# A change to a kernel

A Trainium2 kernel in Tile. Each change is traced through the code before it is run; then its result is given, and at the end why.

## The inputs

From the reference program:

~~~python
D_MODEL = 1024
BATCH = 1
SEQ = 128
DEPTH = 2
DEC_BATCH = 1
DEC_SEQ = 512
PAST_LEN = 128
GRID_W = 64
FNET_GROUPS = 4
FNET_GDIM = 64
FNET_WIDTH = FNET_GROUPS * FNET_GDIM
RET_HEADS = 6
RET_DK = 64
RET_DV = 64
HG_HEADS = 6
HG_DK = 64
HG_DV = 64
RET_WIDTH = RET_HEADS * RET_DV
HG_WIDTH = HG_HEADS * HG_DV
MIX_WIDTH = FNET_WIDTH + RET_WIDTH + HG_WIDTH
IN_SIZES = (FNET_WIDTH,
            RET_HEADS * RET_DK, RET_HEADS * RET_DK, RET_WIDTH, RET_WIDTH,
            HG_HEADS * HG_DK, HG_HEADS * HG_DK, HG_HEADS * HG_DK, HG_WIDTH, HG_WIDTH)
IN_WIDTH = sum(IN_SIZES)
D_FF = -(-(8 * D_MODEL) // (3 * 256)) * 256
CHUNK = 64
ROPE_BASE = 10000.0
LN_EPS = 1e-5
N_MOD = 6
ALPHA = (2 * DEPTH) ** 0.25
BETA = (8 * DEPTH) ** -0.25
kernel_name = "hybrid_fnet_retnet_hgrn2_diffusion_step"
_drawn_inputs = setup_inputs
def setup_inputs(seed: int = 0) -> dict:
    key = jax.random.key(seed)
    ks = jax.random.split(key, 17)
    f32 = jnp.float32
    def nrm(k, shape, s):
        return s * jax.random.normal(k, shape, f32)
    base_decay = np.log(-np.log(1.0 - 2.0 ** (-5.0 - np.arange(RET_HEADS))))
    return {
        "x_prompt": nrm(ks[0], (BATCH, SEQ, D_MODEL), 1.0),
        "x_sample": nrm(ks[1], (DEC_BATCH, DEC_SEQ, D_MODEL), 1.0),
        "c": nrm(ks[2], (DEC_BATCH, D_MODEL), 1.0),
        "state_ret": nrm(ks[3], (DEC_BATCH, DEPTH, 2, RET_HEADS, RET_DK, RET_DV), 0.5),
        "state_hgrn": nrm(ks[4], (DEC_BATCH, DEPTH, 2, HG_HEADS, HG_DK, HG_DV), 0.5),
        "c_ctx": nrm(ks[5], (D_MODEL,), 1.0),
        "w_mod": nrm(ks[6], (DEPTH, D_MODEL, N_MOD * D_MODEL), 0.5 * D_MODEL ** -0.5),
        "b_mod": nrm(ks[7], (DEPTH, N_MOD * D_MODEL), 0.02),
        "w_in": nrm(ks[8], (DEPTH, D_MODEL, IN_WIDTH), D_MODEL ** -0.5),
        "w_out": nrm(ks[9], (DEPTH, MIX_WIDTH, D_MODEL), BETA * MIX_WIDTH ** -0.5),
        "ret_log_decay": jnp.asarray(base_decay, f32) + nrm(ks[10], (DEPTH, 2, RET_HEADS), 0.05),
        "hg_lower_bound": nrm(ks[11], (2, DEPTH, HG_HEADS * HG_DK), 1.0),
        "ln_g": 1.0 + nrm(ks[12], (DEPTH, 2, D_MODEL), 0.02),
        "ln_b": nrm(ks[13], (DEPTH, 2, D_MODEL), 0.02),
        "w_gate": nrm(ks[14], (DEPTH, D_MODEL, D_FF), D_MODEL ** -0.5),
        "w_up": nrm(ks[15], (DEPTH, D_MODEL, D_FF), D_MODEL ** -0.5),
        "w_down": nrm(ks[16], (DEPTH, D_FF, D_MODEL), BETA * D_FF ** -0.5),
    }
def setup_inputs(seed=0):
    import zlib
    import numpy as np
    out = dict(_drawn_inputs(seed))
    spreads = {}
    factors = {'state_ret': 7.103, 'state_hgrn': 169.257}
    for name, (base, spread) in spreads.items():
        noise = np.random.default_rng([zlib.crc32(name.encode()), seed]).standard_normal(out[name].shape)
        drawn = base * np.exp(spread * noise) if base else spread * noise
        out[name] = __import__('jax').numpy.asarray(drawn.astype(out[name].dtype))
    for name, factor in factors.items():
        out[name] = (out[name] * factor).astype(out[name].dtype)
    return out
~~~

## The kernel

This version passes the check below. Parts that the changes do not touch are left out, as marked.

~~~python
from collections import deque
from contextlib import ExitStack
import concourse.bass as bass
import concourse.tile as tile
from concourse import mybir
from concourse._compat import with_exitstack
F32 = mybir.dt.float32
F32R = mybir.dt.float32r
BF16 = mybir.dt.bfloat16
U8 = mybir.dt.uint8
AF = mybir.ActivationFunctionType
ALU = mybir.AluOpType
L = 2
D = 1024
T = 640
NK = 8
NFF = 22
GROUPS = (((0, 4), (4, 4), (8, 4), (12, 4), (16, 6)), ((0, 4), (4, 4), (8, 4), (12, 4), (16, 6)))
ALPHA = float((2 * L) ** 0.25)
EPS = 1e-5
P = dict(pf=(0,), hf=0, hf4=2, vr0=1.0, vr=3.0, ew=5, lm=0, beg=12.0, dve=7.9, pace0=2.8, pace1=2.4, pace2=3.0, r=6.5, b=6.5, lev=2.4, v=6.1, hn=2.9, mixm=6.0, co=3.5, rco=4.0, rcs=3.0, norm=3.0)
HALVES = ((0, 256), (256, 384))
HH = (slice(0, 512), slice(512, 1024))
SWAP16 = [i ^ 16 for i in range(32)]
def pick(t2, p0, p1, off, dims):
    b = t2[p0:p1, 0:1]
    return bass.AP(b.tensor, b.offset + off, [list(list(b.ap)[0])] + [list(d) for d in dims])
class Slots:
    def __init__(self):
        self.rings, self.idle, self.held, self.size, self.n = {}, {}, {}, {}, 0
    def add(self, pool, kind, size, n, own=False):
        for i in range(n):
            self.rings[self.n] = (pool.ring(size, name=f"{kind}_{i}"), own)
            self.idle.setdefault(kind, deque()).append((self.n, self.n))
            self.n += 1
        self.size[kind] = size // 4
    def drop(self, *kinds):
        for kind in kinds:
            self.idle[kind] = deque(e for e in self.idle[kind] if not self.rings[e[1]][1])
    def lasting(self, kind):
        return [e for e in self.idle[kind] if not self.rings[e[1]][1]]
    def move(self, kind, to):
        e = self.lasting(kind)[0]
        self.idle[kind].remove(e)
        self.idle.setdefault(to, deque()).append(e)
        self.size[to] = self.size[kind]
    def view(self, kind, i, name, shape, dt):
        t = self.rings[i][0].tile([128, self.size[kind]], dt, name=name)
        n = 1
        for d in shape[1:]:
            n *= d
        v = t[:, 0:n]
        if len(shape) > 2:
            ax = "abcd"[:len(shape) - 1]
            v = v.rearrange(f"p ({' '.join(ax)}) -> p {' '.join(ax)}", **dict(zip(ax, shape[1:])))
        self.held[id(v)] = (kind, i, v)
        return v
    def get(self, kind, name, shape, dt=F32):
        assert self.idle[kind], f"no {kind} for {name}: {[n for n in self.names(kind)]}"
        return self.view(kind, self.idle[kind].popleft()[1], name, shape, dt)
    def names(self, kind):
        return [str(v.tensor.name) for k, i, v in self.held.values() if k == kind]
    def again(self, t, name, shape, dt=F32):
        kind, i, _ = self.held.pop(id(t))
        return self.view(kind, i, name, shape, dt)
    def rot(self, kind, name, shape, dt=F32):
        i = self.idle[kind].popleft()[1]
        self.idle[kind].append((self.n, i))
        v = self.view(kind, i, name, shape, dt)
        del self.held[id(v)]
        return v
    def free(self, *tiles):
        for t in tiles:
            kind, i, _ = self.held.pop(id(t))
            self.n += 1
            self.idle[kind].append((self.n, i))
    def oldest(self, kinds):
        return min((k for k in kinds if self.idle.get(k)), key=lambda k: self.idle[k][0])
    def can(self, **need):
        return all(sum(len(self.idle.get(c, ())) for c in (("wh", "vh") if k == "W" else (k,))) >= (n() if callable(n) else n)
                   for k, n in need.items())
class Order:
    def __init__(self):
        self.now = 0.0
        self.threads = []
    def pe(self, us):
        self.now += us
    def start(self, gen):
        self.threads.append([gen, 0.0, None])
# ... lines 90 to 103 left out
    def due(self, most=6):
        while most > 0 and self.step():
            most -= 1
    def finish(self):
        while self.threads:
            if not self.step():
                t = [th[1] for th in self.threads if th[1] > self.now]
                assert t, "threads wait for each other"
                self.now = min(t)
class Kernel:
    def __init__(self, ctx, tc, a, outs):
        self.tc, self.nc, self.a, self.outs = tc, tc.nc, a, outs
        nc = tc.nc
        PS = bass.MemoryType.PSUM
        self.const = ctx.enter_context(tc.tile_pool(name="const", bufs=1))
        self.wp = ctx.enter_context(tc.tile_pool(name="wp", bufs=1))
        self.actp = ctx.enter_context(tc.tile_pool(name="actp", bufs=1))
        self.psp = ctx.enter_context(tc.tile_pool(name="psp", bufs=8, space=PS))
        dram = ctx.enter_context(tc.tile_pool(name="dram", bufs=1, space=bass.MemoryType.DRAM))
# ... lines 123 to 129 left out
        self.xd = dram.tile([T, D], F32, name="xd")
        self.gd = dram.tile([L, 2, 2, D], F32, name="gd")
        c = self.const
        def load(name, shape, eng=nc.gpsimd):
            t = c.tile(list(shape), F32, name=name)
            eng.dma_start(t, a[name])
            return t
# ... lines 137 to 139 left out
        self.bonesr = c.tile([128, 128], F32R, name="bonesr")
# ... lines 141 to 146 left out
        self.mhalf = c.tile([128, 1], F32, name="mhalf")
        nc.vector.memset(self.mhalf, -0.5)
        self.epsc = c.tile([128, 1], F32, name="epsc")
        nc.vector.memset(self.epsc, EPS)
        self.jb = c.tile([128, 512], BF16, name="jb")
        self.modV = c.tile([128, L, 6, 2, NK], F32, name="modV")
        self.vT = c.tile([128, 32], F32, name="vT")
    def ps(self, name):
        return self.psp.tile([128, 512], F32, tag="ps", name=name, bufs=8)
    def ax(self, name, dt=F32R):
        return self.get("ax", name, (128, T), dt)
    def hts(self, name):
        return [self.actp.tile([128, NK, T], F32R, tag=f"hT{i}", name=f"{name}{i}", bufs=1) for i in range(2)]
    def split(self, raw, hi, lo, eng=None):
        self.nc.scalar.copy(hi, raw)
        (eng or self.nc.vector).tensor_tensor(lo, raw, hi.bitcast(F32), ALU.subtract)
    def loadw(self, src, kind=None, eng=None):
        kind = kind or self.mem.oldest(("wh", "vh"))[0]
        raw = self.mem.rot("wr", "wraw", (128, 1024))
        self.nc.sync.dma_start(raw, src)
        hi, lo = self.get(kind + "h", "whi", (128, 1024), F32R), self.get(kind + "l", "wlo", (128, 1024), F32R)
        self.split(raw, hi, lo, eng)
        return hi, lo
    def mm3(self, out, lh, ll, rh, rl, first, last):
        mm = self.nc.tensor.matmul
        mm(out, lh, rh, start=first, stop=False)
        mm(out, lh, rl, start=False, stop=False)
        mm(out, ll, rh, start=False, stop=last)
    def fm_half(self, w, hT, h, name):
        ps = self.ps(name)
        c0, n = HALVES[h]
        for k in range(NK):
            ks = slice(k * 128, (k + 1) * 128)
            self.mm3(ps[:, :n], w[0][:, ks], w[1][:, ks], hT[0][:, k, c0:c0 + n], hT[1][:, k, c0:c0 + n],
                     k == 0, k == NK - 1)
        return ps
    def silu_c(self, rp):
        nc = self.nc
        cvec = self.cvec
        cs = rp.tile([128, NK, 32], F32, name="cs")
        nc.vector.memset(cs, 0.0)
        csg = rp.tile([128, NK, 2], F32, name="csg")
        nc.scalar.activation(out=csg, in_=cvec, func=AF.Sigmoid)
        nc.vector.tensor_tensor(cs[:, :, 0:2], csg, cvec, ALU.mult)
        return cs
    def modulation0_k(self, ps, cs, wm, k):
        for j in range(4):
            c0 = 512 * (k % 2) + 128 * j
            self.nc.tensor.matmul(ps[32 * j:32 * j + 32, 0:128], cs[:, k, :], wm[:, c0:c0 + 128],
                                  start=(k == 0), stop=(k == NK - 1), tile_position=(0, 32 * j))
    def modulation0_rows(self, rp, ps):
        rows = rp.tile([128, 128], F32, tag="mrows", name="mrows", bufs=2)
        self.nc.vector.tensor_copy(rows, ps[:, 0:128])
        return rows
    def modulation0(self, rows, q):
        nc = self.nc
        pt = self.ps("modpt")
        nc.tensor.transpose(pt[:, 0:128], rows, self.ident)
        ks = slice(2 * q, 2 * q + 2)
        for w in range(2):
            src = pt[:, 0:128].rearrange("p (w b s) -> p w s b", w=2, b=2)[:, w, 0:2, :]
            nc.vector.tensor_tensor(self.modV[:, 0, w, :, ks], src,
                                    self.bmf[:, 0, w, ks].unsqueeze(1).to_broadcast([128, 2, 2]), ALU.add)
        v = self.modV[:, 0, 1, :, ks]
        nc.vector.tensor_scalar(v, v, 1.0, None, ALU.add)
    def modulation(self, l, which, pace, dve):
# ... lines 213 to 218 left out
        acc = self.const.tile([128, 6, 2, 2, NK], F32, name="acc", tag="acc", bufs=1)
        ahead, tails = deque(), deque()
        def load(h, n, k):
            wt = again(wts.popleft(), "wm", (128, 512))
            wts.append(wt)
            r0 = (which[n] * NK + k) * 128
            keep(nc.sync.dma_start(wt, self.a["w_modT"][l, r0:r0 + 128, h * 512:(h + 1) * 512]))
            ahead.append((h, n, k, wt))
        def finish_tails(left):
            while len(tails) > left:
                t, d = tails.popleft()
                keep(nc.scalar.activation(out=t, in_=t, func=AF.Copy, accum_out=d))
        for h in range(2):
            for s in range(2):
                csb[s] = again(csb[s], "csb", (128, 512))
                nc.sync.dma_start(csb[s], self.a["crow"][s, h * 512:(h + 1) * 512].unsqueeze(0).to_broadcast([128, 512]))
                if dve:
                    j = again(wts.popleft(), "junk", (128, 512))
# ... lines 237 to 259 left out
        for n, w in enumerate(which):
            v = self.modV[:, l, w] if w not in (2, 5) else acc[:, n, 0]
            nc.vector.tensor_tensor(v, acc[:, n, 0], acc[:, n, 1], ALU.add)
            nc.vector.tensor_tensor(v, v, self.bmf[:, l, w].unsqueeze(1).to_broadcast([128, 2, NK]), ALU.add)
            if w in (1, 4):
                nc.vector.tensor_scalar(v, v, 1.0, None, ALU.add)
# ... lines 266 to 272 left out
    def ln_rs(self, sp, st):
        nc = self.nc
        ag = sp.tile([128, 2], F32, tag="bnag", name="bnag", bufs=2)
        nc.vector.bn_aggr(ag, st)
        ve = sp.tile([128, 1], F32, tag="bnve", name="bnve", bufs=2)
        nc.gpsimd.tensor_scalar(ve, ag[:, 1:2], EPS, None, ALU.add)
        rs = sp.tile([128, 1], F32, tag="bnrs", name="bnrs", bufs=2)
        nc.gpsimd.tensor_tensor(rs, ve, self.mhalf, ALU.pow)
        return ag, rs
    def ln_scale(self, sp, st):
        ag, rs = self.ln_rs(sp, st)
        nm = sp.tile([128, 1], F32, tag="bnnm", name="bnnm", bufs=2)
        self.nc.vector.tensor_scalar(nm, ag[:, 0:1], rs, -1.0, ALU.mult, ALU.mult)
        return rs, nm
    def stats(self, sp):
        return sp.tile([128, 2, 6], F32, tag="bnst", name="bnst", bufs=4)
    def norm(self, sp, x, st):
        nc = self.nc
        rs, nm = self.ln_scale(sp, st)
        xn = sp.tile([128, D], F32, tag="y", name="xn", bufs=2)
        for h in range(2):
            nc.scalar.activation(out=xn[:, HH[h]], in_=x[:, HH[h]], func=AF.Identity, scale=rs, bias=nm)
        return xn
    def norm_T(self, sp, l, which, t, xn, hT, fast, parts=((0, 4), (4, 4))):
        nc = self.nc
        s = 1 if t == 4 else 0
        for k0, n in parts:
            pt = self.ps("lnT")
            for kk in range(n):
                k = k0 + kk
                nc.tensor.transpose(pt[:, kk * 128:(kk + 1) * 128], xn[:, k * 128:(k + 1) * 128], self.ident)
            hf = sp.tile([128, n, 128], F32, tag="hf", name="hf", bufs=2)
            for kk in range(n):
# ... lines 306 to 312 left out
            hs = hT[0][:, k0:k0 + n, t * 128:(t + 1) * 128]
            nc.scalar.copy(hs, hf)
            (nc.vector if fast else nc.gpsimd).tensor_tensor(hT[1][:, k0:k0 + n, t * 128:(t + 1) * 128], hf,
                                                             hs.bitcast(F32), ALU.subtract)
    def unit(self, fn, needs=(), us=2.6, mem=None):
        self.units.append((fn, tuple(needs), us, mem or {}))
    def have(self, *keys):
        return all(self.at.get(k, 1e18) <= self.o.now for k in keys)
    def mark(self, key, us=0.0):
        self.at[key] = self.o.now + us
    def run_units(self, ahead=6):
        o = self.o
        while self.units:
            o.due()
            for i, (fn, needs, us, mem) in enumerate(self.units[:ahead]):
                if self.have(*needs) and self.can(**mem):
                    del self.units[i]
                    fn()
                    o.pe(us)
                    break
            else:
# ... lines 334 to 336 left out
    def tm_weights(self, l, g):
        return [self.loadw(self.a["w_tm"][l, g, j]) for j in range(2)]
    def tm_part(self, ps, t, ws, hT, half):
        for k in range(4 * half, 4 * half + 4):
            wh, wl = ws[half]
            ks = slice((k % 4) * 256, (k % 4 + 1) * 256)
            ts = slice(t * 128, (t + 1) * 128)
            self.mm3(ps[:, 0:256], hT[0][:, k, ts], hT[1][:, k, ts], wh[:, ks], wl[:, ks], k == 0, k == NK - 1)
    def tm_unit(self, l, g, t, ws, hT):
        ps = self.ps("tps")
        for half in range(2):
            self.tm_part(ps, t, ws, hT, half)
        if g == 3:
            self.mark(("V", l, g, t), P["v"])
            self.nc.scalar.copy(self.Us[:, t, :] if t < 4 else self.Up, ps[:, 0:256])
        else:
            self.tm_out(l, g, t, ps, 2)
    def tm_out(self, l, g, t, ps, n):
        self.mark(("V", l, g, t), P["v"])
        for j in range(n):
            i = 2 * g + j
            dst = (self.VH[i] if i < 3 else self.VR[i - 3])[:, t, :]
            (self.nc.scalar.copy if j % 2 else self.nc.vector.tensor_copy)(dst, ps[:, j * 128:(j + 1) * 128])
    def tm_part0(self, ps, t, w, hT, q):
        ts = slice(t * 128, (t + 1) * 128)
        for k in (2 * q, 2 * q + 1):
            ks = slice((k % 2) * 512, (k % 2 + 1) * 512)
            self.mm3(ps, hT[0][:, k, ts], hT[1][:, k, ts], w[0][:, ks], w[1][:, ks], k == 0, k == NK - 1)
    def v_tiles(self, names):
        return [self.get("ax", n, (128, 5, 128)) for n in names]
    def tm_units(self, l, g, hT, needs=()):
        ws = {}
        def one(t):
            if g not in ws:
                ws[g] = self.tm_weights(l, g)
            self.tm_unit(l, g, t, ws[g], hT)
            if t == 4:
                for w in ws[g]:
                    self.free(*w)
        for t in range(5):
            self.unit(lambda t=t: one(t), [("hT", l, t)] + list(needs), 2.6, {"W": 2} if t == 0 else None)
    def mixers(self, l, hT, mp):
        nc, a, o = self.nc, self.a, self.o
        self.mp = mp
        wa = a["w_fm"][l]
        mem = self.mem
        mem.add(mp, "m4", 4096, 4, True)
        mem.add(mp, "m3", 3072, 6, True)
        mem.add(mp, "m2", 2048, 8, True)
        self.raws, self.mix = [None] * 6, [None] * NK
        mskf = self.m4("mskf", (128, 7, 128))
        nc.sync.dma_start(mskf, a["masks"])
        self.msk = mp.tile([128, 7, 128], U8, name="msk")
        nc.vector.tensor_copy(self.msk, mskf)
        self.free(mskf)
        self.forget_bounds(l)
        self.PF, self.PK = self.m3("PF", (128, 2, 3, 128)), self.m3("PK", (128, 2, 3, 128))
        self.Pq = self.m2("Pq", (128, 3, 128))
        self.Us, self.Up = self.m4("Us", (128, 4, 256)), self.m2("Up", (128, 256))
        self.hg = {}
        w = {}
        def half(i, h, name, us):
            if h == 0:
                w[i] = self.loadw(wa[i])
            ps = self.fm_half(w[i], hT, h, name)
            if h:
                self.free(*w[i])
            return ps
        hn = [[("hT", l, 0), ("hT", l, 1)], [("hT", l, 2), ("hT", l, 3), ("hT", l, 4)]]
        def b_unit(c, i, h):
            ps = half(3 * c + i, h, f"p{i}", 0)
            if i == 0 and h == 0:
                self.hg[c] = (self.m4("F", (128, 2, 512)), self.m4("K", (128, 2, 512)), self.m2("q"))
            F, K, q = self.hg[c]
            cols = slice(h * 256, (h + 1) * 256)
            if i < 2:
                parts = [(ps[:, 0:256], F[:, 1 - i, cols], K[:, i, cols])]
                if h:
                    parts.append((ps[:, 256:384], self.PF[:, 1 - i, c, :], self.PK[:, i, c, :]))
                for src, f, k in parts:
                    nc.scalar.activation(out=f, in_=src, func=AF.Sigmoid)
# ... lines 418 to 424 left out
            else:
                for src, d in [(ps[:, 0:256], q[:, cols])] + ([(ps[:, 256:384], self.Pq[:, c, :])] if h else []):
                    nc.scalar.activation(out=d, in_=src, func=AF.Sigmoid)
                    nc.vector.tensor_tensor(d, d, src, ALU.mult)
# ... lines 429 to 468 left out
        def add(fn, n, *args, needs=(), mem=({}, {})):
            def run(h):
                fn(*args, h)
                self.mark(("u", l, fn, *args, h))
            first = []
            if n > 1 and args != (0, 0):
                c, i = args
                first = [("u", l, fn, c, i - 1, 1) if i else ("u", l, fn, c - 1, n - 1, 1)]
            for h in range(2):
                self.unit(lambda h=h: run(h), hn[h] + list(needs) + (first if h == 0 else [("u", l, fn, *args, 0)]),
                          2.6 if h == 0 else 3.9, dict(mem[h], W=1) if h == 0 else mem[h])
# ... lines 480 to 492 left out
        def early_weights():
            for n, k in enumerate(self.korder):
                i = max(0, n - 2)
                yield lambda: ("u", l, e_unit, min(P["ew"] + i, 5), 0) in self.at and self.can(W=2 if n < 7 else 1)
                self.wo[k] = self.loadw(a["w_out"][l, k * 128:(k + 1) * 128, :])
        def more_room():
            yield lambda: self.have(("Hdone",), ("Rdone",), ("Fdone",))
            for _ in range(4):
                yield lambda: len(mem.lasting("m4")) >= 2
                mem.move("m4", "vh")
                mem.move("m4", "vl")
# ... lines 504 to 518 left out
    def m4(self, name, shape=(128, 1024), dt=F32):
        return self.get("m4", name, shape, dt)
    def m3(self, name, shape=(128, 768), dt=F32):
        return self.get("m3", name, shape, dt)
    def m2(self, name, shape=(128, 512), dt=F32):
        return self.get("m2", name, shape, dt)
    def forget_bounds(self, l):
        nc, mp, hlb = self.nc, self.mp, self.hlb
        if l == 0:
            return
        mxv = mp.tile([128, 2, 3], F32, name="mxv")
        nc.vector.tensor_tensor(mxv, hlb[:, :, 0, :], hlb[:, :, 1, :], ALU.max)
        ex = mp.tile([128, 2, 2, 3], F32, name="ex")
        for d in range(2):
            nc.vector.tensor_tensor(ex[:, :, d, :], hlb[:, :, d, :], mxv, ALU.subtract)
        nc.scalar.activation(out=ex, in_=ex, func=AF.Exp)
        sm = mp.tile([128, 2, 3], F32, name="sm")
        nc.vector.tensor_tensor(sm, ex[:, :, 0, :], ex[:, :, 1, :], ALU.add)
        nc.vector.reciprocal(sm, sm)
        for d in range(2):
            nc.vector.tensor_tensor(ex[:, :, d, :], ex[:, :, d, :], sm, ALU.mult)
        self.lb = mp.tile([128, 2, 3], F32, name="lbv")
        nc.vector.tensor_tensor(self.lb, ex[:, :, 0, :], ex[:, :, 1, :], ALU.add)
        nc.vector.tensor_tensor(self.lb, self.lb, ex[:, :, 0, :], ALU.subtract)
        self.om = mp.tile([128, 2, 3], F32, name="om")
        nc.vector.tensor_scalar(self.om, self.lb, -1.0, 1.0, ALU.mult, ALU.add)
    def decay_rates(self):
        nc, c = self.nc, self.const
        ea = c.tile([128, L, 2, 6], F32, name="ea")
        nc.scalar.activation(out=ea, in_=self.lda, func=AF.Exp)
        nc.vector.tensor_scalar(ea, ea, -1.0, None, ALU.mult)
        ec = c.tile([128, L, 3, 2], F32, name="ec")
        nc.scalar.activation(out=ec, in_=self.ldc, func=AF.Exp)
        nc.vector.tensor_scalar(ec, ec, -1.0, None, ALU.mult)
        gam = c.tile([128, L, 3, 2], F32, name="gam")
        nc.scalar.activation(out=gam, in_=ec, func=AF.Exp, scale=128.0)
        zt = c.tile([128, L, 2, 6], F32, name="zt")
# ... lines 556 to 559 left out
    def decays(self, l):
        nc, mp, a = self.nc, self.mp, self.a
        rt = self.m2("rt", (128, 4, 128))
        nc.sync.dma_start(rt, a["rtab"])
# ... lines 564 to 570 left out
        DT = self.DT = self.m3("DT", (128, 6, 128))
# ... lines 572 to 574 left out
        nc.scalar.activation(out=DT, in_=DT, func=AF.Exp)
        nc.vector.tensor_tensor(DT, DT, self.ident.unsqueeze(1).to_broadcast([128, 6, 128]), ALU.add)
        self.free(rt)
    def cross_states(self, l, kind, ct, KT, Tsc, V, S):
        nc, a = self.nc, self.a
        pu = self.ps("U")[:, 0:384].rearrange("p (d n v) -> p d n v", d=2, n=3)
        for n in range(3):
            for d in range(2):
                tt, cc = (4, n) if ct is None else ((n if d == 0 else n + 1), ct)
                for hh in range(2):
                    hs = slice(64 * hh, 64 * hh + 64)
                    nc.tensor.matmul(pu[hs, d, n, :], KT[:, d, n, hs], V[cc][:, tt, hs], start=True, stop=True)
        self.o.pe(1.35)
        self.free(KT)
        if ct is None:
            fs = self.m2("fs", (128, 2, 3, 64))
            nc.scalar.copy(fs, pu)
            for hh in range(2):
                for d in range(2):
# ... lines 594 to 602 left out
    def new_states(self, l, kind, ct):
        S = self.m4("S", (128, 2, 4, 64))
        for hh in range(2):
            hs = slice(64 * hh, 64 * hh + 64)
            self.nc.sync.dma_start(S[hs, :, 0, :], self.a["s0"][l, kind, ct, hs, :, hs])
        if kind == 0:
            self.center(S[:, :, 0, :], S[:, :, 0, :], 2, 1)
        return S
    def cross_out(self, kind, ct, AT, S, Qd, V):
        nc = self.nc
        base = 3 if kind == 0 else 0
        po = self.ps("o")
        nu = 3 if ct is None else 4
        for u in range(nu):
            tt, cc = (4, u) if ct is None else (u, ct)
            out = po[:, u * 128:(u + 1) * 128]
            if ct is not None:
                for d in range(2):
                    for hh in range(2):
                        hs = slice(64 * hh, 64 * hh + 64)
                        nc.tensor.matmul(out[hs], S[hs, d, u if d == 0 else 3 - u, :], Qd[d][hs, u * 128:(u + 1) * 128],
                                         start=(d == 0), stop=False)
            for hh in range(2):
                v = V[cc][:, tt] if ct is not None or kind else self.prompt_v(cc)[:, 0]
                nc.tensor.matmul(out[64 * hh:64 * hh + 64], v[:, 64 * hh:64 * hh + 64], AT[:, hh, u, :],
                                 start=(ct is None), stop=True)
        self.o.pe(3.2 if ct is not None else 1.0)
        self.free(AT)
        if ct is None:
            for c in range(3):
                nc.scalar.copy(self.raws[base + c][:, 512:640], po[:, c * 128:(c + 1) * 128])
            self.free(*V)
        else:
            self.free(S)
            self.owed -= kind == 0
            self.raws[base + ct] = self.get("ax", "raw", (128, T))
            nc.scalar.copy(self.raws[base + ct][:, 0:512], po)
    def center(self, out, x, n, heads=2):
        nc = self.nc
        m = self.mp.tile([128, 8], F32, tag="cmean", name="cmean", bufs=1)[:, 0:n]
        xv, ov = (v.rearrange("p a (h v) -> p a h v", h=heads) for v in (x, out))
        m4 = m.rearrange("p (a h) -> p a h", h=heads)
        nc.vector.tensor_reduce(m4, xv, axis=mybir.AxisListType.X, op=ALU.add)
        nc.vector.scalar_tensor_tensor(ov, m4.unsqueeze(3).to_broadcast([128, n // heads, heads, 64]), -1.0 / 64, xv,
                                       ALU.mult, ALU.add)
    def hgrn(self, l, ct):
# ... lines 649 to 653 left out
        if ct is None:
            bases = (self.PF, self.PK, self.Pq)
            F, K = (t.rearrange("p d c w -> p d (c w)") for t in (self.PF, self.PK))
            q = self.Pq.rearrange("p c w -> p (c w)")
        else:
            bases = self.hg.pop(ct)
            F, K, q = bases
        nu = 3 if ct is None else 4
        W = nu * 128
        Qx = self.m4("Qx", (128, 2, W))
        ks = self.m2("ks", (128, W))
        nc.gpsimd.tensor_tensor(ks, K[:, 0, :], K[:, 1, :], ALU.add)
        nc.vector.tensor_tensor(Qx, F, q.unsqueeze(1).to_broadcast([128, 2, W]), ALU.mult)
        AT = self.m4("AT", (128, 2, nu, 128))
        Qf, Kf = Qx.rearrange("p d w -> p (d w)"), K.rearrange("p d w -> p (d w)")
        Tt, toff = F.rearrange("p d w -> p (d w)"), 0
        Tn, tnext = self.m4("Tm", (128, 2 * W)), 0
        Cs = deque(self.m2("C") for _ in range(2))
        def composite(lev):
            s = 1 << lev
            C = self.mem.again(Cs.popleft(), "C", (128, W))
            Cs.append(C)
            nc.scalar.copy(pick(C, 0, 128, 0, [[2 * s, W // s // 2], [s, 2], [1, s]]),
                           pick(Kf, 0, 128, 0, [[2 * s, W // s // 2], [W + s, 2], [1, s]]))
            return C
        C = composite(0)
        yield 2.0
        pd = [self.ps("pd") for _ in range(2)]
        for u in range(nu):
            for hh in range(2):
                pr, us = slice(64 * hh, 64 * hh + 64), slice(u * 128, (u + 1) * 128)
                nc.tensor.matmul(pd[hh][:, us], ks[pr, us], q[pr, us], start=True, stop=True)
        self.o.pe(0.44 * nu)
        self.free(ks, bases[2])
        for hh in range(2):
            nc.scalar.copy(AT[:, hh], pd[hh][:, 0:W].rearrange("p (u i) -> p u i", u=nu))
        yield 1.0
        S = None
        for lev in range(7):
            s = 1 << lev
            nb = W // s
            np_ = nb // 2
            pl = [self.ps("pl") for _ in range(2)]
            for u in range(nu):
                for hh in range(2):
                    p0 = 64 * hh
                    nc.tensor.matmul(pl[hh][:, u * 128:(u + 1) * 128], C[p0:p0 + 64, u * 128:(u + 1) * 128],
                                     pick(Qf, p0, p0 + 64, u * 128, [[2 * s, 64 // s], [W + s, 2], [1, s]]),
                                     start=True, stop=True)
            self.o.pe(0.44 * nu)
            for d in range(2):
                kv = pick(Kf, 0, 128, d * (W + s), [[2 * s, np_], [1, s]])
                tv = pick(Tt, 0, 128, toff + (nb + 1 if d == 0 else 0), [[2, np_], [0, s]])
                self.kv.tensor_tensor(kv, kv, tv, ALU.mult)
            if lev < 6:
                C = composite(lev + 1)
            self.kv.tensor_tensor(pick(Tn, 0, 128, tnext, [[np_, 2], [1, np_]]),
                                  pick(Tt, 0, 128, toff, [[nb, 2], [2, np_]]),
                                  pick(Tt, 0, 128, toff + 1, [[nb, 2], [2, np_]]), ALU.mult)
            qv = pick(Qf, 0, 128, 0, [[W + s, 2], [2 * s, np_], [1, s]])
            nc.vector.tensor_tensor(qv, qv, pick(Tt, 0, 128, toff + 1, [[nb - 1, 2], [2, np_], [0, s]]), ALU.mult)
            for hh in range(2):
                pv = pl[hh][:, 0:W].rearrange("p (u i) -> p u i", u=nu)
                if lev < 5:
                    nc.vector.copy_predicated(AT[:, hh], self.msk[:, lev, :].unsqueeze(1).to_broadcast([128, nu, 128]), pv)
                else:
                    for b in range(128 // s):
                        rows, cols = (slice(s * i, s * i + s) for i in (b, b ^ 1))
                        nc.scalar.copy(AT[rows, hh, :, cols], pv[rows, :, cols])
            Tt, toff, tnext = Tn, tnext, tnext + 2 * np_
            if lev == 0:
                self.free(bases[0])
            if lev == 5:
                self.free(*Cs)
            if lev == 4 and ct is not None:
                yield lambda: self.can(m4=1)
                S = self.new_states(l, 1, ct)
            if lev == 1:
                self.mark(("Hfree", ct))
            yield P["lev"]
        self.mark(("Hlast", ct))
        yield lambda: self.can(m3=1)
        pk = [self.ps("pk") for _ in range(2)]
        KT = self.m3("KT", (128, 2, 3, 128))
        for d in range(2):
            for n in range(3):
                u = n if ct is None or d == 0 else n + 1
                nc.tensor.transpose(pk[d][:, n * 128:(n + 1) * 128], K[:, d, u * 128:(u + 1) * 128], self.ident)
            nc.scalar.copy(KT[:, d], pk[d][:, 0:384].rearrange("p (n c) -> p n c", n=3))
        self.o.pe(0.7)
        self.free(bases[1])
        yield 1.6
        Tsc = lambda d, c: Tn[:, toff + (1 - d) * nu + c:toff + (1 - d) * nu + c + 1]
        yield lambda: self.have(*(("V", l, g, t) for g in (0, 1) for t in range(5)))
        self.cross_states(l, 1, ct, KT, Tsc, self.VH, S)
        self.free(Tn)
        yield P["co"]
        yield lambda: ct is None or self.can(ax=1)
        self.cross_out(1, ct, AT, S, (Qx[:, 1, :], Qx[:, 0, :]), self.VH)
        self.free(Qx)
        if ct is None:
            self.mark(("Hdone",), 0.0)
    def prompt_v(self, c):
        t, i = self.RP[c // 2], 3 + c % 2
        return t[:, i:i + 1, :]
    def retention(self, l, ct):
# ... lines 760 to 767 left out
        else:
            q, k = bases = (self.rqk.pop((ct, 0)), self.rqk.pop((ct, 1)))
        nu = 3 if ct is None else 4
        pl = [self.ps("pr") for _ in range(2)]
        for u in range(nu):
            for hh in range(2):
                pr, us = slice(64 * hh, 64 * hh + 64), slice(u * 128, (u + 1) * 128)
                nc.tensor.matmul(pl[hh][:, us], k[pr, us], q[pr, us], start=True, stop=True)
        pk = self.ps("pk")
        for u in range(nu):
            nc.tensor.transpose(pk[:, u * 128:(u + 1) * 128], k[:, u * 128:(u + 1) * 128], self.ident)
        self.o.pe(0.55 * nu)
        KT = self.m3("KT", (128, 2, 3, 128))
        pkv = pk.rearrange("p (u h k) -> p u h k", u=4, h=2)
        for d in range(2):
            kt = KT[:, d].rearrange("p u (h k) -> p u h k", h=2)
            if ct is None:
                z = self.zt[:, d, :].rearrange("p (c h) -> p c h", h=2).unsqueeze(3).to_broadcast([128, 3, 2, 64])
                nc.vector.tensor_tensor(kt, pkv[:, 0:3], z, ALU.mult)
            else:
# ... lines 788 to 791 left out
        AT = self.m4("AT", (128, 2, nu, 128))
        for hh in range(2):
            if ct is None:
                dv = self.DT.rearrange("p (c h) i -> p h c i", h=2)[:, hh]
            else:
                dv = self.DT[:, 2 * ct + hh, :].unsqueeze(1).to_broadcast([128, nu, 128])
            nc.vector.tensor_tensor(AT[:, hh], pl[hh][:, 0:nu * 128].rearrange("p (u i) -> p u i", u=nu), dv, ALU.mult)
        Qd = S = None
        if ct is not None:
            Qx = self.m4("Qr", (128, 2, 512))
            for d in range(2):
                nc.gpsimd.tensor_tensor(Qx[:, d, :].rearrange("p (u i) -> p u i", u=4),
                                        q.rearrange("p (u i) -> p u i", u=4),
                                        self.G[:, ct, d, :].unsqueeze(1).to_broadcast([128, 4, 128]), ALU.mult)
            Qd = (Qx[:, 0, :], Qx[:, 1, :])
            S = self.new_states(l, 0, ct)
            V = self.VR[ct]
# ... lines 809 to 815 left out
        yield lambda: ct is None or self.can(ax=1)
        self.cross_out(0, ct, AT, S, Qd, self.VR)
        self.mark(("Rlast", l, ct))
        if ct is None:
# ... lines 820 to 824 left out
    def head_norms(self, l, kind):
# ... lines 826 to 829 left out
        HV = ((0, 320), (320, 320))
# ... lines 831 to 840 left out
        for i in range(3):
            sq = sqs[i]
            for c0, n in HV:
                pv = self.ps("var")
                ins = [(self.bonesr, p[:, c0:c0 + n]) for p in parts[i]] if kind else [(self.bones, sq[:, c0:c0 + n])]
                for w, x in ins:
                    nc.tensor.matmul(pv[:, :n], w, x, start=x is ins[0][1], stop=x is ins[-1][1])
                nc.scalar.activation(out=sq[:, c0:c0 + n], in_=pv[:, :n], func=AF.Ln, bias=self.epsc)
            if kind:
                self.free(*parts[i])
# ... lines 851 to 858 left out
    def fourier(self, l):
        nc, a, mp = self.nc, self.a, self.mp
        yield lambda: self.have(*(("V", l, 3, t) for t in range(5))) and self.can(m4=3, m3=3, ax=2)
        U = self.Us
# ... lines 863 to 873 left out
        of = [self.ax(f"of{c}", F32) for c in range(2)]
        for par in range(2):
# ... lines 876 to 883 left out
            for c in range(2):
                ch = slice(c * 128, (c + 1) * 128)
                pf = self.ps("fp")
                for tt in range(2):
# ... lines 888 to 896 left out
                for cs in range(2):
                    cc = slice(cs * 256, (cs + 1) * 256)
                    self.mm3(po[:, 0:256], c64r[:, 0, cs, :], c64r[:, 1, cs, :], ph[:, cc], plo[:, cc], cs == 0, cs == 1)
                self.o.pe(0.7)
                nc.scalar.copy(of[c][:, 0:512].rearrange("p (k r) -> p r k", r=2)[:, par, :], po[:, 0:256])
                yield 0.5
            self.free(ph, plo)
        self.free(ue, c64r)
        for c in range(2):
            ch = slice(c * 128, (c + 1) * 128)
            pp = self.ps("fpp")
            nc.tensor.matmul(pp[:, 0:256], self.Up[:, ch], dp, start=True, stop=True)
            p2 = self.m2("p2", (128, 256))
            nc.scalar.copy(p2, pp[:, 0:256])
            yield 1.0
            po = self.ps("fo")
            for cs in range(2):
                nc.tensor.matmul(po[:, 0:128], c64[:, cs, :], p2[:, cs * 128:(cs + 1) * 128], start=(cs == 0), stop=(cs == 1))
            self.o.pe(0.9)
            nc.scalar.copy(of[c][:, 512:640], po[:, 0:128])
# ... lines 917 to 925 left out
    def feed(self, l, fp):
        nc, a, o = self.nc, self.a, self.o
        korder, wo = self.korder, self.wo
        xr = fp.tile([128, 5, D], F32, name="xr")
        for t in range(5):
            nc.sync.dma_start(xr[:, t, :], (a["x"] if l == 0 else self.xd)[t * 128:(t + 1) * 128, :])
        def pin(ins, late):
            if late:
                self.tc.keep_in_program_order(ins)
        def gates(g):
            r = []
            for s in range(2):
                gt = fp.tile([128, D], F32, tag="gate", name="gate", bufs=2)
                pin(nc.sync.dma_start(gt, self.gd[l, g, s, :].unsqueeze(0).to_broadcast([128, D])), g)
                r.append(gt)
            return r
        def lnpar(i):
            r = []
            for nm in ("ln_g", "ln_b"):
                v = fp.tile([128, D], F32, tag=nm, name=nm)
                pin(nc.sync.dma_start(v, a[nm][l, i, :].unsqueeze(0).to_broadcast([128, D])), i)
                r.append(v)
            return r
        def residual(t, h, ps, g, first, st=None):
            x, gt = xr[:, t, HH[h]], g[1 if t == 4 else 0]
            nc.vector.tensor_tensor(ps, ps, gt[:, HH[h]], ALU.mult)
            if first:
                nc.vector.scalar_tensor_tensor(x, x, ALPHA, ps, ALU.mult, ALU.add)
            else:
                nc.vector.tensor_tensor(x, x, ps, ALU.add)
            if st is not None:
                nc.vector.bn_stats(st[:, h, :], x)
        def post(t, x, st, par, key, which, hT, dst):
# ... lines 959 to 961 left out
            y = fp.tile([128, D], F32, tag="y", name="y", bufs=2)
            mu = fp.tile([128, 1], F32, tag="bnmu", name="bnmu", bufs=2)
# ... lines 964 to 980 left out
            def later():
                yield begin + P["beg"] - o.now
                for part in ((0, 4), (4, 4)):
                    with self.tc.high_priority(offset=2000):
                        self.norm_T(fp, key[1], which, t, xn, hT, fast, (part,))
                    o.pe(0.45)
                    if not fast and part[0] == 0:
                        yield 0.1
                self.mark(key, P["norm"])
# ... lines 990 to 1019 left out
        def later_modulation():
            yield lambda: ("gu", l, P["lm"]) in self.at
            if l == 0:
                yield from self.modulation(0, (5,), P["pace1"], False)
                yield from self.modulation(1, range(6), P["pace2"], False)
# ... lines 1025 to 1029 left out
        def gu_unit(f, h):
            if f not in wgu:
                wgu[f] = (self.loadw(a["w_gate"][l, f]), self.loadw(a["w_up"][l, f], eng=nc.gpsimd if f in P["pf"] else None))
                sgs[f] = fp.tile([128, T], F32, tag="sg", name="sg", bufs=1)
# ... lines 1034 to 1069 left out
        def last(t, x, st):
            if l < L - 1:
                post(t, x, st, par1, ("hT", l + 1, t), 0, hT, self.xd[t * 128:(t + 1) * 128, :])
            else:
                post(t, x, st, par1, None, 0, None,
                     self.outs["ys"][t * 128:(t + 1) * 128, :] if t < 4 else self.outs["yp"])
        def gu(f, h):
            self.unit(lambda: gu_unit(f, h), hn[h] + ([("gu", l, f)] if h else []), 5.2 if h == 0 else 7.8,
                      {"W": 2} if h == 0 else {"ax": 2})
# ... lines 1079 to 1096 left out
            def tm2(g, t):
                if g not in ws:
                    ws[g] = self.tm_weights(l + 1, g)
                    self.mark(("tm2", g))
                self.tm_unit(l + 1, g, t, ws[g], hT)
                left[g] -= 1
                if not left[g]:
                    for w in ws[g]:
                        self.free(*w)
# ... lines 1106 to 1116 left out
def trunk(ctx: ExitStack, tc: tile.TileContext, a, outs):
    ctx.enter_context(tc.manual_schedule(engines={mybir.EngineType.PE}))
    K = Kernel(ctx, tc, a, outs)
    nc = tc.nc
    K.o, K.units, K.at, K.dve, K.kv = Order(), [], {}, 0.0, nc.gpsimd
    hT = K.hts("hT")
    with tc.tile_pool(name="ini", bufs=1) as ip:
# ... lines 1124 to 1130 left out
        def load_x(*ts):
            for t in ts:
                xt = ip.tile([128, D], F32, tag="x0", name="x0", bufs=5)
                nc.sync.dma_start(xt, a["x"][t * 128:(t + 1) * 128, :])
                xts.append(xt)
        load_x(*range(5))
        for q in range(4):
            for kp in range(4):
# ... lines 1139 to 1141 left out
                else:
                    w = ip.tile([128, 1024], F32, tag="wm", name="wm", bufs=4)
# ... lines 1144 to 1153 left out
        pss, mps = [None] * 5, [None] * 4
        def weights(q, *ks):
            if mps[q] is None:
                mps[q] = K.ps("modps")
            for k in ks:
                K.modulation0_k(mps[q], cs, wms[4 * q + k // 2], k)
        def norm(t, q):
            K.norm_T(ip, 0, 0, t, xts[t], hT, t % 2 == 0, ((2 * q, 2),))
        def part(t, q):
            if q == 0:
                pss[t] = K.ps("tps")
            K.tm_part0(pss[t], t, ws[q], hT, q)
            if q == 3:
                K.tm_out(0, 0, t, pss[t], 4)
                K.mark(("V", 0, 1, t), P["v"])
# ... lines 1169 to 1172 left out
        def between():
            K.o.pe(2.1)
            K.o.due()
# ... lines 1176 to 1199 left out
    for l in range(L):
        K.VR += K.v_tiles(("VR1", "VR2"))
        with tc.tile_pool(name=f"M{l}", bufs=1) as mp:
            K.mixers(l, hT, mp)
        with tc.tile_pool(name=f"F{l}", bufs=1) as fp:
            hT = K.feed(l, fp)
def _tables():
    import numpy as np
    f = np.float32
    def r12(v):
        v = np.ascontiguousarray(v, f)
        b = v.view(np.uint32)
        b = (b + np.uint32(0x7FF) + ((b >> np.uint32(12)) & np.uint32(1))) & np.uint32(0xFFFFF000)
        return b.view(f)
# ... lines 1214 to 1218 left out
    t["rtab"] = np.stack([np.maximum(rel, 0), np.maximum(-rel, 0), np.tile(i + 1, (128, 1)), np.tile(128 - i, (128, 1))],
# ... lines 1220 to 1222 left out
    for lev in range(7):
# ... lines 1224 to 1233 left out
    def two_parts(v):
        v = v.astype(f)
        h = r12(v)
        return np.stack([h, v - h])
# ... lines 1238 to 1255 left out
    def n(v):
        return np.asarray(v)
# ... lines 1258 to 1267 left out
    tiles = []
# ... lines 1269 to 1289 left out
        for hh in range(2):
# ... lines 1291 to 1293 left out
_OUTS = {"yp": (128, D), "ys": (512, D), "sr": (L, 2, 6, 64, 64), "sh": (L, 2, 6, 64, 64)}
def kernel(**inputs):
# ... lines 1296 to 1300 left out
    for k, v in _arrange(**inputs).items():
        arrays[f"in_{k}"] = v
        args[k] = nc.dram_tensor(f"in_{k}", v.shape, mybir.dt.from_np(v.dtype), kind="ExternalInput").ap()
    for k, s in _OUTS.items():
        outs[k] = nc.dram_tensor(f"out_{k}", s, F32, kind="ExternalOutput").ap()
# ... lines 1306 to 1311 left out
~~~

## The check

Each version is built for the chip and then run in the instruction-level simulator with its race detector on. The run must end, and the outputs must be finite and agree with the reference within bounds. A version can fail by a data race, a semaphore race, a deadlock, NaN or inf, wrong values, a read of memory that it has not written, or a refusal by the build. The simulator fills memory that was never written with NaN and refuses most reads of bytes that still belong to an earlier tile. Tile gives a tile its slot at its first write; tiles of one tag take their slots in the order in which the code first writes them, while other ready work may be reordered; a deadlock over slots is found when the kernel is built. The race detector takes semaphore waits and drains, with what follows from them, as order. Queue order serves between TensorE's matmuls and transposes, except in the row-tile case below; on another engine it does not order a compute instruction's write after an earlier compute instruction's read, whatever the distance. It also counts as data races, when nothing orders them, two engines on one PSUM bank and 32-partition quadrant, reads included; two matmuls from different row tiles of one tiling mode into one bank and quadrant; and two Pool instructions in which different Q7 cores both read or both write the same 16 partitions, the cores being counted from each operand's start partition. A wait on an engine's compute instruction covers its earlier compute instructions. Most reads of SBUF or PSUM bytes last written under another tensor's name are refused, padding included.

## Change 1, to the kernel above

~~~diff
--- before.py
+++ after.py
@@ -386,8 +386,9 @@
         self.raws, self.mix = [None] * 6, [None] * NK
         mskf = self.m4("mskf", (128, 7, 128))
         nc.sync.dma_start(mskf, a["masks"])
-        self.msk = mp.tile([128, 7, 128], U8, name="msk")
-        nc.vector.tensor_copy(self.msk, mskf)
+        self.msk = mp.tile([128, 5, 64], U8, name="msk")
+        for b in (slice(0, 64), slice(64, 128)):
+            nc.vector.tensor_copy(self.msk[b], mskf[b, 0:5, b])
         self.free(mskf)
         self.forget_bounds(l)
         self.PF, self.PK = self.m3("PF", (128, 2, 3, 128)), self.m3("PK", (128, 2, 3, 128))
@@ -678,28 +679,35 @@
             return C
         C = composite(0)
         yield 2.0
-        pd = [self.ps("pd") for _ in range(2)]
-        for u in range(nu):
-            for hh in range(2):
-                pr, us = slice(64 * hh, 64 * hh + 64), slice(u * 128, (u + 1) * 128)
-                nc.tensor.matmul(pd[hh][:, us], ks[pr, us], q[pr, us], start=True, stop=True)
+        A = AT.rearrange("p h u i -> p (h u) i")
+        def halves(name):
+            return [self.ps(name)[:, 0:W // 2].rearrange("p (u i) -> p u i", u=nu) for _ in range(2)]
+        def blocks():
+            for u in range(nu):
+                for hh in range(2):
+                    for b in range(2):
+                        t0 = u * 128 + 64 * b
+                        yield slice(64 * hh, 64 * hh + 64), slice(64 * b, 64 * b + 64), hh, u, b, t0
+        pd = halves("pd")
+        for pr, rows, hh, u, b, t0 in blocks():
+            nc.tensor.matmul(pd[hh][rows, u], ks[pr, t0:t0 + 64], q[pr, t0:t0 + 64], start=True, stop=True)
         self.o.pe(0.44 * nu)
         self.free(ks, bases[2])
         for hh in range(2):
-            nc.scalar.copy(AT[:, hh], pd[hh][:, 0:W].rearrange("p (u i) -> p u i", u=nu))
+            nc.scalar.copy(AT[:, hh, :, 0:64], pd[hh])
         yield 1.0
         S = None
         for lev in range(7):
             s = 1 << lev
             nb = W // s
             np_ = nb // 2
-            pl = [self.ps("pl") for _ in range(2)]
-            for u in range(nu):
-                for hh in range(2):
-                    p0 = 64 * hh
-                    nc.tensor.matmul(pl[hh][:, u * 128:(u + 1) * 128], C[p0:p0 + 64, u * 128:(u + 1) * 128],
-                                     pick(Qf, p0, p0 + 64, u * 128, [[2 * s, 64 // s], [W + s, 2], [1, s]]),
-                                     start=True, stop=True)
+            pl = halves("pl")
+            for pr, rows, hh, u, b, t0 in blocks():
+                if lev < 6:
+                    qs = pick(Qf, pr.start, pr.stop, t0, [[2 * s, 32 // s], [W + s, 2], [1, s]])
+                else:
+                    qs = Qf[pr, (1 - b) * W + t0 + 64 - 128 * b:(1 - b) * W + t0 + 128 - 128 * b]
+                nc.tensor.matmul(pl[hh][rows, u], C[pr, t0:t0 + 64], qs, start=True, stop=True)
             self.o.pe(0.44 * nu)
             for d in range(2):
                 kv = pick(Kf, 0, 128, d * (W + s), [[2 * s, np_], [1, s]])
@@ -712,14 +720,20 @@
                                   pick(Tt, 0, 128, toff + 1, [[nb, 2], [2, np_]]), ALU.mult)
             qv = pick(Qf, 0, 128, 0, [[W + s, 2], [2 * s, np_], [1, s]])
             nc.vector.tensor_tensor(qv, qv, pick(Tt, 0, 128, toff + 1, [[nb - 1, 2], [2, np_], [0, s]]), ALU.mult)
+            if lev == 6:
+                nc.scalar.copy(A[64:128, :, 64:128], A[64:128, :, 0:64])
             for hh in range(2):
-                pv = pl[hh][:, 0:W].rearrange("p (u i) -> p u i", u=nu)
                 if lev < 5:
-                    nc.vector.copy_predicated(AT[:, hh], self.msk[:, lev, :].unsqueeze(1).to_broadcast([128, nu, 128]), pv)
+                    nc.vector.copy_predicated(AT[:, hh, :, 0:64], self.msk[:, lev, :].unsqueeze(1).to_broadcast([128, nu, 64]),
+                                              pl[hh])
+                elif lev == 5:
+                    for b in range(4):
+                        rows, cols = slice(32 * b, 32 * b + 32), slice(32 - 32 * (b % 2), 64 - 32 * (b % 2))
+                        nc.scalar.copy(AT[rows, hh, :, cols], pl[hh][rows, :, cols])
                 else:
-                    for b in range(128 // s):
-                        rows, cols = (slice(s * i, s * i + s) for i in (b, b ^ 1))
-                        nc.scalar.copy(AT[rows, hh, :, cols], pv[rows, :, cols])
+                    for b in range(2):
+                        rows = slice(64 * b, 64 * b + 64)
+                        nc.scalar.copy(AT[rows, hh, :, 64 - 64 * b:128 - 64 * b], pl[hh][rows])
             Tt, toff, tnext = Tn, tnext, tnext + 2 * np_
             if lev == 0:
                 self.free(bases[0])
~~~

### Trace

1. The hunks, in order.
 - `self.msk` shrinks from [128,7,128] to [128,5,64] U8 and is filled by two VectorE copies, one per 64-partition half of `mskf`.
 - The `pd` matmuls become 64×64 blocks into two PSUM tiles viewed [128,nu,64]. `A` is a merged view of `AT`, and `halves` and `blocks` are helpers. The ScalarE copy now fills only `AT[:, hh, :, 0:64]`.
 - The `pl` matmuls are cut the same way, with a separate operand for level 6.
 - The evacuation changes: a compact `copy_predicated` for levels 0-4, a four-band copy at level 5, and at level 6 a new SBUF copy inside `A` followed by two half copies.

2. Mask indices. `mskf[b, 0:5, b]` with b = 0:64 takes partitions 0-63, levels 0-4, columns 0-63. With b = 64:128 it takes partitions 64-127, columns 64-127. Both outputs are `self.msk[b]`, shape [64,5,64], and the shapes match. Could a level need more? The only printed reader uses `self.msk[:, lev, :]` under `lev < 5`, so indices 0-4 suffice. Both halves are written before any read. The copies are fp32 to U8 in SBUF, with input and output starting on the same partition. The lines that build the masks are partly left out. The pairing is visible in the old lev ≥ 5 code: rows of block b against columns of block b^1. For s ≤ 16 a pair spans 2s ≤ 32 and lies inside one 64-block. Whatever the old masks did outside the diagonal 64-blocks was overwritten at old level 6, so dropping those columns loses nothing.

3. `pd` by hand with nu = 4, W = 512. `halves` takes 256 columns, viewed [128,4,64]; for the prompt nu = 3 it takes 192, viewed [128,3,64]. First trips: u=0, hh=0, b=0 gives pr 0:64, rows 0:64, t0 = 0; then b=1 gives rows 64:128, t0 = 64. Middle: u=2, hh=1, b=0 has pr 64:128, rows 0:64, t0 = 256. Last: u=3, hh=1, b=1 has t0 = 448, ending at 512 = W. The output `pd[hh][rows, u]` is [64,64]; the stationary operand gives M = 64 and the moving one N = 64, with K = 64. Keys 64b.. meet queries 64b.., the diagonal block in compact columns. All 128 partitions of the read region are written before the ScalarE copy.

4. Does the new tile placement break a TensorE rule? Contraction starts at 0 or 64 and output partitions start at 0 or 64, so tile positions (0,0), (0,64), (64,0) and (64,64) occur. The Trainium skill takes the row from the operands' start partition and the column from the output's; all four are legal multiples of 32. Different row tiles of one tiling mode into one bank and quadrant would race. However, row tile 0 (hh=0) writes only `pd[0]` and row tile 64 only `pd[1]`, two separate `self.ps` tiles and so two banks. Within a bank, b=0 and b=1 share a row tile and use different quadrants. Slot reuse of a bank has a reader's release between old and new matmuls, which Tile turns into a wait. The race is closed by the `hh` index of the bank.

5. `start=True` on each block: it clears written-bits over the bank and quadrants touched, not data. Every block is written once with `stop=True` and nothing accumulates onto it, so a later block's clear cannot harm an earlier one.

6. Queries for levels 0-5. `pick(Qf, ..., t0, [[2 * s, 32 // s], [W + s, 2], [1, s]])` yields (32/s)·2·s = 64 elements. Level 0: 32 pairs, the first element of each from `Qx[:,0]`, the second from `Qx[:,1]`. Level 5: one pair, 32 from direction 0 at t0, 32 from direction 1 at t0+32. t0 is a multiple of 64 and hence of 2s, so pairs start at the same boundaries as in the old 128-wide operand; the old columns 64b..64b+63 are exactly these. The largest address at W = 512 is W+s+t0+(32//s-1)*2s+s-1, which is 1023 for t0 = 448, inside 1024.

7. Level 6. Old: columns 0-63 used direction 0, columns 64-127 used direction 1. New b=0 (keys 0-63): slice from W+u*128+64 to W+u*128+128, direction 1, queries 64-127. New b=1: t0 = u*128+64, so the slice is u*128 to u*128+64, direction 0, queries 0-63. For u=3, b=0 the end is 512+512 = 1024, in bounds. Keys `C[pr, t0:t0+64]` are unchanged. `C` is freed at level 5 as before, and the `self.o.pe` and yield values are unaltered, so the thread interleaving at that point does not shift.

8. Evacuation, levels 0-5. `copy_predicated` has output [128,nu,64], mask broadcast [128,nu,64], data `pl[hh]` [128,nu,64]: one PSUM operand, equal shapes. Level 5: b=0 rows 0:32, cols 32:64; b=1 rows 32:64, cols 0:32; b=2 rows 64:96, cols 32:64; b=3 rows 96:128, cols 0:32. Compact columns, correct partner in each case, start partitions at quadrants.

9. Does level 6 lose the lower diagonal block? Before the hh loop, `A[64:128, :, 64:128]` receives `A[64:128, :, 0:64]`, for both hh since `A` merges h and u (h stride nu*128, u stride 128, so the merge is exact). Then b=0 writes rows 0:64, cols 64:128, and b=1 writes rows 64:128, cols 0:64. After that all four quarters hold their values: upper diagonal from levels 0-5, lower diagonal from the copy, two off-diagonals from `pl`. Columns 64-127 are not read before these writes; `cross_out` reads later.

10. Is the new copy ordered? Its source was last written by ScalarE at level 5 and by VectorE earlier; its source is then overwritten by ScalarE b=1. Queue order alone would not order that write after the read. These accesses go through views of the same `AT` tile outside any critical block, and Tile records RAW, WAR and WAW per access and generates the waits. Source and destination columns are disjoint and both start on partition 64. ScalarE reading and writing SBUF is legal.

11. Names: `pr.start`, `rows`, `W`, `nu`, `AT` are all bound before use, `AT` before `A`. The helper's inner `yield` belongs to `blocks`, not to the thread. `self.held` still has the original `AT`, so `self.free(AT)` works. PSUM tile count per level stays two, and SBUF use falls.

12. Weighing: no fault was found. The riskiest access is the in-place shift at level 6, closed by `if lev == 6` standing before the overwriting loop together with Tile's WAR tracking. Next is the row-tile choice, closed by the bank per `hh`. The forecast is a pass, with the remaining doubt in left-out lines and the mask table.

Verdict before the run: it passes the check (chance of passing: 89 in 100).

### Result

The version passed the check. It also gave the right result on a Trainium2 chip.

## Why change 1 passed

A near version failed with a data race:

~~~text
PsumBankConflict: PSUM bank conflict (core 0): PE WRITE(pd_1151) and the earlier PE WRITE(pd_1151) both use PSUM bank 7, partitions 0-31, and nothing orders them: the earlier instruction is PE instruction #509 and engine PE is only synchronized with PE instructions through #412. PSUM collision: two Tensor Engine matmuls from different row tiles (stationary operands at SBUF partitions 0 and 64, tiling mode 64x64) write the same PSUM bank quadrant (partitions 0-63 and 0-63) without ordering. The PE array runs different row tiles of one tiling mode concurrently; on trn2 this is NRT error 1004 (PSUM_COLLISION) at 4 or more fp32 columns per matmul and silently wrong sums at 1-2 columns.
[cut]
~~~

From that version to this one (the hunks that bear on the fault; one other is left out):

~~~diff
--- before.py
+++ after.py
@@ -681,6 +681,6 @@
         yield 2.0
         A = AT.rearrange("p h u i -> p (h u) i")
-        def halves(ps):
-            return ps[:, 0:W].rearrange("p (g i) -> p g i", i=64)
+        def halves(name):
+            return [self.ps(name)[:, 0:W // 2].rearrange("p (u i) -> p u i", u=nu) for _ in range(2)]
         def blocks():
             for u in range(nu):
@@ -688,11 +688,12 @@
                     for b in range(2):
                         t0 = u * 128 + 64 * b
-                        yield slice(64 * hh, 64 * hh + 64), slice(64 * b, 64 * b + 64), hh * nu + u, b, t0
-        pd = self.ps("pd")
-        for pr, rows, g, b, t0 in blocks():
-            nc.tensor.matmul(halves(pd)[rows, g], ks[pr, t0:t0 + 64], q[pr, t0:t0 + 64], start=True, stop=True)
+                        yield slice(64 * hh, 64 * hh + 64), slice(64 * b, 64 * b + 64), hh, u, b, t0
+        pd = halves("pd")
+        for pr, rows, hh, u, b, t0 in blocks():
+            nc.tensor.matmul(pd[hh][rows, u], ks[pr, t0:t0 + 64], q[pr, t0:t0 + 64], start=True, stop=True)
         self.o.pe(0.44 * nu)
         self.free(ks, bases[2])
-        nc.scalar.copy(A[:, :, 0:64], halves(pd))
+        for hh in range(2):
+            nc.scalar.copy(AT[:, hh, :, 0:64], pd[hh])
         yield 1.0
         S = None
@@ -701,11 +702,11 @@
             nb = W // s
             np_ = nb // 2
-            pl = self.ps("pl")
-            for pr, rows, g, b, t0 in blocks():
+            pl = halves("pl")
+            for pr, rows, hh, u, b, t0 in blocks():
                 if lev < 6:
                     qs = pick(Qf, pr.start, pr.stop, t0, [[2 * s, 32 // s], [W + s, 2], [1, s]])
                 else:
                     qs = Qf[pr, (1 - b) * W + t0 + 64 - 128 * b:(1 - b) * W + t0 + 128 - 128 * b]
-                nc.tensor.matmul(halves(pl)[rows, g], C[pr, t0:t0 + 64], qs, start=True, stop=True)
+                nc.tensor.matmul(pl[hh][rows, u], C[pr, t0:t0 + 64], qs, start=True, stop=True)
             self.o.pe(0.44 * nu)
             for d in range(2):
~~~

The change could most easily have broken in the TensorE writes. Heads `hh` 0 and 1 contract on SBUF partitions 0-63 and 64-127, as they did before the change, so their 64×64 blocks belong to two row tiles of one tiling mode. Both write partitions 0-63 and 64-127 of PSUM. `halves` returns two `self.ps(name)` tiles, and `pd[hh][rows, u]` and `pl[hh][rows, u]` send each head to its own. Each such tile is [128, 512] fp32, one whole bank, so the two row tiles of one `pd` or `pl` pair do not meet in a bank. Within one bank the two values of `b` share a row tile.

The near version took one `pd = self.ps("pd")` and indexed it with `hh * nu + u`, so both heads wrote one bank. Its message names exactly this: stationary operands at partitions 0 and 64, mode 64x64, both writing partitions 0-63 of bank 7 with nothing ordering them. The deciding rule comes from the Trainium skill's PSUM page and from the message: queue order does not serve between different row tiles of one tiling mode on one bank and quadrant. The near version's `pl` had the same shape; its failure there is not shown by the run.

The trace in hindsight. The forecast was right. Step 4 decided it: row tile 0 writes only `pd[0]`, row tile 64 only `pd[1]`, in separate banks, which is the risk the near version met. Recounted and holding: 64 elements per level 0-5 operand, top address 1023 at level 5 (512+32+448+31), level 6 ends at 1024, mask columns and the four level 5 bands. Step 2 rests partly on the left-out mask table, inferring it from the pairing; the correct output settles that doubt. Step 10 rests on Tile ordering the overwrite after the read on ScalarE; the clean race check settles that in the simulator. The final ranking put the level 6 shift above the row-tile choice, though the near version broke at the latter.

To carry over. When matmuls are cut into smaller tiles, list each one's stationary start partition and its output bank and quadrant, and check that different row tiles of one tiling mode write different banks or quadrants, or that a wait or an explicit drain orders them.
